# A change to a kernel

A Trainium2 kernel in raw Bass. Each change is traced through the code before it is run; then its result is given, and at the end why.

## The inputs

From the reference program:

~~~python
D_MODEL = 1024
BATCH = 1
SEQ = 256
DEPTH = 2
MEM_LEN = 256
CONV_CH = D_MODEL // 4
CONV_WIDTH = 31
CONV_PAD = (CONV_WIDTH - 1) // 2
DIFF_HEADS = 4
DIFF_W = D_MODEL // 2
DIFF_DV = DIFF_W // DIFF_HEADS
DIFF_DH = DIFF_DV // 2
DIFF_QK_W = DIFF_HEADS * 2 * DIFF_DH
MEM_HEADS = 4
MEM_W = D_MODEL // 4
MEM_DH = MEM_W // MEM_HEADS
MIX_W = CONV_CH + DIFF_W + MEM_W
IN_W = 2 * CONV_CH + 2 * DIFF_QK_W + DIFF_W + MEM_W
D_FF = 4 * D_MODEL
N_BUCKETS = 32
MAX_DISTANCE = 128
Q_BLOCK = 128
ALPHA = (2.0 * DEPTH) ** 0.25
BETA = (8.0 * DEPTH) ** -0.25
LN_EPS = 1e-5
DEPTH_2 = 1
CHUNK = 64
EPS = 1e-6
ATTN_HEADS = 16
HEAD_DIM = 64
Q_RANK = 256
KV_RANK = 128
IDX_HEADS = 16
IDX_DIM = 64
TOPK_MAX = 256
NUM_BUCKETS = 32
D_INNER = 2 * D_MODEL
SSD_HEADDIM = 64
SSD_HEADS = D_INNER // SSD_HEADDIM
SSD_GROUPS = 8
D_STATE = 128
CONV_W = 4
CONV_DIM = D_INNER + 2 * SSD_GROUPS * D_STATE
D_FF_2 = -(-8 * D_MODEL // (3 * 256)) * 256
IN_COLS = int(sum(IN_SIZES))
def setup_inputs(seed=0):
    out = dict(first_inputs(seed))
    for name, value in second_inputs(seed + 1).items():
        if name != "x":
            out[name + "_2"] = value
    return out
def setup_inputs(seed=0):
    import zlib
    import numpy as np
    out = dict(_drawn_inputs(seed))
    spreads = {}
    factors = {'conv_b': 7.12,
     'conv_ln_g': 8.0,
     'conv_ln_b': 8.0,
     'lambda_q1': 3.715,
     'lambda_k1': 3.048,
     'lambda_q2': 4.105,
     'lambda_k2': 4.213,
     'diff_norm_g': 8.0,
     'post_norm_mix_2': 3.797,
     'pre_norm_ffn_2': 2.833,
     'post_norm_ffn_2': 4.113,
     'q_norm_2': 5.859,
     'kv_norm_2': 8.0,
     'rel_bias_2': 4.253,
     'kidx_norm_2': 6.589,
     'conv_b_2': 8.0,
     'd_skip_2': 3.568,
     'ssd_norm_2': 4.002}
    for name, (base, spread) in spreads.items():
        noise = np.random.default_rng([zlib.crc32(name.encode()), seed]).standard_normal(out[name].shape)
        drawn = base * np.exp(spread * noise) if base else spread * noise
        out[name] = __import__('jax').numpy.asarray(drawn.astype(out[name].dtype))
    for name, factor in factors.items():
        out[name] = (out[name] * factor).astype(out[name].dtype)
    return out
~~~

## The kernel

This version passes the check below. Parts that the changes do not touch are left out, as marked.

~~~python
from contextlib import ExitStack
import numpy as np
import concourse.bass as bass
from concourse import mybir
ALU = mybir.AluOpType
ACT = mybir.ActivationFunctionType
F32 = mybir.dt.float32
I32 = mybir.dt.int32
X = mybir.AxisListType.X
P = 128
T = 256
TT = T // P
D = 1024
DC = D // P
DEPTH = 2
# ... lines 16 to 20 left out
LN_EPS = 1e-5
RMS_EPS = 1e-6
RING = 3
ACCS = 4
# ... lines 25 to 35 left out
LAYER_ROWS = {"b_in": (0, 18), "conv_b": (18, 2), "conv_ln_g": (20, 2), "conv_ln_b": (22, 2), "b_out": (24, 8),
              "ln1_g": (32, 8), "ln1_b": (40, 8), "ln2_g": (48, 8), "ln2_b": (56, 8), "diff_norm_g": (64, 1),
              "conv_w": (65, 62)}
SHARED_ROWS = {"emb_ln_g": (0, 8), "emb_ln_b": (8, 8), "ada_b_2": (16, 48), "pre_norm_mix_2": (64, 8),
# ... lines 40 to 54 left out
SSD_HEADS = 32
# ... lines 56 to 80 left out
    before = 16 * DEPTH * LAYER_UNITS // RING
    return before + 16 * sum(len(BLOCK_UNITS[m]) for m in range(n % RING, n + 1, RING))
class Steps:
# ... lines 84 to 89 left out
        self.before, self.layer, self.n = self.n, layer, self.n
# ... lines 91 to 93 left out
    def mark(self, ins):
        self.n += 1
        ins.then_inc(self.semaphore, 1)
    def sync(self, back=0):
        self.engine.wait_ge(self.semaphore, self.layer * self.per_layer + self.n - back)
    def link(self, ins):
        self.mark(ins)
        self.sync()
def build(nc, a, out, stop=None):
    with ExitStack() as ctx:
# ... lines 104 to 108 left out
        ident = sb("ident", [P, P])
        sumcol = sb("sumcol", [P, 1])
        ones = sb("ones", [P, 4, P])
        pcol = sb("pcol", [P, 5, P])
# ... lines 113 to 139 left out
        lo = sb("lo", [P, 1])
# ... lines 141 to 145 left out
        posk = sb("posk", [P, 64], I32)
        posq = hid[:, 30, :].bitcast(I32)
        post = sb("post", [P, TT], I32)
        posqf = sb("posqf", [P, T])
        thr = sb("thr", [P, 64])
        postf = sb("postf", [P, TT])
        adm = sb("adm", [P, TT, T])
        per_head = sb("per_head", [P, 3, SSD_HEADS])
        expa = sb("expa", [P, SSD_HEADS])
        dskip = sb("dskip", [P, 16])
# ... lines 156 to 188 left out
        silc = sb("silc", [P, 2, DC])
# ... lines 190 to 192 left out
        prow = small[:, 0:3, :].rearrange("p a (b c) -> p (a b) c", c=P)
# ... lines 194 to 198 left out
        bn = sb("bn", [P, TT, 2, 6])
        mv = sb("mv", [P, TT, 2])
        rs0 = sb("rs0", [P, TT])
        xtok = hid[:, 0:8, :].rearrange("p a b -> p (a b)").rearrange("p (t d) -> p t d", t=TT)
        mtok = hid[:, 8:16, :].rearrange("p a b -> p (a b)").rearrange("p (t d) -> p t d", t=TT)
# ... lines 204 to 209 left out
        consts_in, x_in, mem_in, small_in, bias_out, bias_in = map(sem, (
# ... lines 211 to 213 left out
        filled = sem("filled")
        drained = sem("drained")
        act_seq, dve_seq = sem("act_seq"), sem("dve_seq")
        silc_exp = sem("silc_exp")
        ada_summed, ada_full, ada_back = sem("ada_summed"), sem("ada_full"), sem("ada_back")
        xnorm, xnorm_exp = sem("xnorm"), sem("xnorm_exp")
        le_ready, zeroed = sem("le_ready"), sem("zeroed")
# ... lines 221 to 228 left out
        h_ready, xtok_ready = sem("h_ready"), sem("xtok_ready")
# ... lines 230 to 235 left out
        pos_in, consts2_in, adm_ready = sem("pos_in"), sem("consts2_in"), sem("adm_ready")
# ... lines 237 to 239 left out
        pre_used, silu_done = sem("pre_used"), sem("silu_done")
        dt_sum, dt_exp, dt_log, da_ready = map(sem, ("dt_sum", "dt_exp", "dt_log", "da_ready"))
        cb_full, cb_free, ab_full, d_ready, dexp_ready, m_ready = map(sem, (
            "cb_full", "cb_free", "ab_full", "d_ready", "dexp_ready", "m_ready"))
        gate_used, ys_ready, zy_ready, zsq_ready, gy_ready, mix2_ready = map(sem, (
            "gate_used", "ys_ready", "zy_ready", "zsq_ready", "gy_ready", "mix2_ready"))
        xres_ready, hf_ready, fin_ready, msq_ready = map(sem, ("xres_ready", "hf_ready", "fin_ready", "msq_ready"))
        units = layer_units()
# ... lines 248 to 266 stand in the diff
                    sp.wait_ge(used, l * LAYER_UNITS + n + 1)
                    whole = a[name].rearrange("k (l n) -> l k n", l=DEPTH) if name == "ada_w_2" else a[name]
                    src = whole[bass.ds(l, 1), k0 * P:(k0 + kn) * P, c0:c0 + cn]
                    sp.dma_start(ring[:, s, 0:kn, 0:cn], src.rearrange("o (k p) n -> p (o k) n", p=P))\
                        .then_inc(loaded[s], 16)
            for n, parts in enumerate(BLOCK_UNITS):
                s = n % RING
                sp.wait_ge(used, DEPTH * LAYER_UNITS + n + 1)
                flat = ring[:, s].rearrange("p k n -> p (k n)")
                for name, k0, kn, c0, cn, at_col in parts:
                    if name == "w_uv_2":
                        sp.dma_start(flat[:, 0:1024].rearrange("p (h d) -> p h d", d=64),
                                     a[name].rearrange("h c d -> c h d")).then_inc(loaded[s], 16)
                        continue
                    src = a[name][k0 * P:(k0 + kn) * P, c0:c0 + cn].rearrange("(k p) n -> p k n", p=P)
                    dst = ring[:, s, 0:kn, at_col:at_col + cn] if cn <= UCOLS else flat[:, 0:kn * cn].rearrange("p (k n) -> p k n", n=cn)
                    sp.dma_start(dst, src).then_inc(loaded[s], 16)
            for t in range(TT):
                sp.wait_ge(out_ready, 2 * t + 2)
                sp.dma_start(out[0, t * P:(t + 1) * P, :], otok[:, t, :]).then_inc(stored, 16)
            sp.wait_ge(stored, 16 * TT)
        @block.gpsimd
        def _(pool):
            for dst, name in ((tri, "k_tri"), (lo, "k_lo"), (diff, "k_diff"), (tab2, "rel_bias_2")):
                pool.dma_start(dst[:, :], a[name]).then_inc(consts2_in, 16)
            pool.dma_start(groups[:, :, :], a["k_groups"]).then_inc(consts2_in, 16)
            for i, name in enumerate(("dt_bias_2", "a_log_2", "d_skip_2")):
                pool.dma_start(per_head[:, i, :], a[name].rearrange("(o h) -> o h", o=1).broadcast_to([P, SSD_HEADS]))\
                    .then_inc(consts2_in, 16)
            positions = a["positions_2"]
            for g in range(4):
                pool.dma_start(posk[32 * g:32 * g + 32, :], positions[:, 64 * g:64 * g + 64].broadcast_to([32, 64])).then_inc(pos_in, 16)
# ... lines 299 to 305 stand in the diff
                for t in range(TT):
# ... lines 307 to 323 stand in the diff
            act.dma_start(prow[:, 3, :], a["conv_w_2"].rearrange("t (c p) -> (t c) p", p=P)).then_inc(small_in, 16)
            act.dma_start(prow[0:32, 4, :], a["conv_b_2"].rearrange("(c p) -> c p", p=P)).then_inc(small_in, 16)
            for j in range(2):
                act.dma_start(prow[32:33, 4, 64 * j:64 * j + 64], a["kidx_norm_2"].rearrange("(o d) -> o d", o=1))\
                    .then_inc(small_in, 16)
            steps = Steps(act, act_seq, ACT_STEPS)
            act.sem_inc(drained, ACCS)
            act.sem_inc(pt_ready, 1)
            act.sem_inc(o_drained, 1)
            bank = [0]
            def full():
                act.wait_ge(filled, steps.layer * LAYER_ACCS + bank[0] + 1)
# ... lines 336 to 360 stand in the diff
                    c = 2 * j + i
                    ins = act.activation(x[:, c, :], b[:, i, :], ACT.Identity, scale=pcol[:, 2, c:c + 1],
                                         bias=pcol[:, 2, 8 + c:9 + c])
                    ins.then_inc(drained if i else x_ready, 1)
            def exponentials(i):
                act.wait_ge(nm_ready, l * STEPS + i + 1)
                for j in range(2):
                    ins = act.activation(pr[:, i % 2, j, :], lg[:, i % 2, j, :], ACT.Exp, bias=nm[:, i % 2, j:j + 1],
                                         accum_out=zz[:, i % 2, j:j + 1])
                ins.then_inc(exp_done, 1)
            def weights_back(i, n):
                act.wait_ge(t_full, l * STEPS + i + 1)
                act.activation(pt[:, i % 2, 0:n, :], ptb[:, 0:n, :], ACT.Copy).then_inc(pt_ready, 1)
            def output_back(i):
# ... lines 375 to 377 left out
                if i < DIFF_STEPS:
                    ins = act.activation(dst, pvb[:, 0, :], ACT.Identity, bias=lcol[:, 2 + h:3 + h])
                else:
                    ins = act.activation(dst, pvb[:, 0, :], ACT.Copy)
# ... lines 382 to 394 left out
            def norm_out(g0, b0, count):
                for c in range(DC):
                    act.wait_ge(yn_ready, count + c // 2 + 1)
                    act.activation(x[:, c, :], y[:, c, :], ACT.Identity, scale=pc[:, g0 + c:g0 + c + 1],
                                   bias=pc[:, b0 + c:b0 + c + 1]).then_inc(x_ready, 1)
            def statistics(which):
                b = full()
                act.activation(st[:, :, :], b[:, :, :], ACT.Copy).then_inc(drained, 1)
                act.wait_ge(var_ready, 2 * l + which + 1)
                steps.link(act.activation(stw[:, 0, :], stw[:, 0, :], ACT.Ln, bias=LN_EPS))
                act.activation(stw[:, 1, :], stw[:, 0, :], ACT.Exp, scale=-0.5).then_inc(rstd_ready, 1)
# ... lines 406 to 408 left out
            with act.Fori(0, DEPTH) as l:
                steps.begin_layers(l)
                bank[0] = 0
                def full():
                    act.wait_ge(filled, l * LAYER_ACCS + HEAD_ACCS + bank[0] + 1)
                    bank[0] += 1
                    return acc[(bank[0] - 1) % ACCS]
# ... lines 416 to 420 left out
                ins.then_inc(drained, 1)
                b = full()
                act.activation(vm, b[:, :, :], ACT.Copy).then_inc(drained, 1)
# ... lines 424 to 427 left out
                ins.then_inc(drained, 1)
# ... lines 429 to 431 left out
                ins.then_inc(drained, 1)
                for j in range(2):
# ... lines 434 to 436 left out
                    ins.then_inc(drained, 1)
                for j in range(2):
# ... lines 439 to 443 left out
                    ins.then_inc(drained, 1)
                for k in range(STEPS + 2):
                    slot(k)
                    if k < 2:
                        b = full()
                        act.activation(v[:, 2 * k:2 * k + 2, :], b[:, :, :], ACT.Copy).then_inc(drained, 1)
                    elif k < 4:
                        b = full()
                        biased(qmT[:, k - 2, :], b[:, 0, :], 14 + k).then_inc(drained, 1)
                    elif k in (4, 6, 8, 10):
                        h = (k - 4) // 2
                        b = full()
                        act.activation(rst[:, h % 2, :], b[:, 0, :], ACT.Ln, bias=LN_EPS).then_inc(drained, 1)
                        act.wait_ge(drained, l * LAYER_ACCS + HEAD_ACCS + ACCS + bank[0])
                        act.activation(rst[:, h % 2, :], rst[:, h % 2, :], ACT.Exp, scale=-0.5).then_inc(rms_ready, 1)
                    if k == 5:
                        b = full()
                        act.activation(cst[:, 0, :], b[:, 0, :], ACT.Copy).then_inc(drained, 1)
# ... lines 462 to 464 left out
                    if k == 7:
                        b = full()
                        act.activation(cst[:, 1, :], b[:, 0, :], ACT.Ln, bias=LN_EPS).then_inc(drained, 1)
                        act.wait_ge(drained, l * LAYER_ACCS + HEAD_ACCS + ACCS + bank[0])
                        act.activation(cst[:, 1, :], cst[:, 1, :], ACT.Exp, scale=-0.5).then_inc(cstat, 1)
                    if k == 9:
                        act.wait_ge(cnorm, l + 1)
                        for i in range(2):
                            ins = act.activation(ca[:, i, :], cy[:, i, :], ACT.Identity, scale=pc[:, 20 + i:21 + i],
                                                 bias=pc[:, 22 + i:23 + i])
                            steps.mark(ins)
                        steps.sync()
                        act.activation(ce, ca, ACT.Exp, scale=-1.0).then_inc(cexp, 1)
                for j in range(4):
# ... lines 479 to 481 left out
                    ins.then_inc(drained, 1)
# ... lines 483 to 486 left out
                for j in range(FC // 2):
                    b = full()
                    act.activation(hid[:, 2 * j:2 * j + 2, :], b[:, :, :], ACT.Relu).then_inc(drained, 1)
                    act.wait_ge(drained, l * LAYER_ACCS + HEAD_ACCS + ACCS + bank[0])
                    act.activation(hid[:, 2 * j:2 * j + 2, :], hid[:, 2 * j:2 * j + 2, :], ACT.Square).then_inc(h_ready, 1)
                act.wait_ge(ada_full, l + 1)
                act.activation(mod[:, bass.ds(l, 1), :].rearrange("p o c -> p (o c)"),
                               ptb[:, 0, 0:24], ACT.Copy).then_inc(ada_back, 1)
                for j in range(4):
                    b = full()
                    act.activation(y[:, 2 * j:2 * j + 2, :], b[:, :, :], ACT.Copy).then_inc(drained, 1)
# ... lines 498 to 505 left out
            def copied(dst, src, func=ACT.Copy, **more):
                act.activation(dst, src, func, **more).then_inc(drained, 1)
            def own_drain():
                act.wait_ge(drained, DONE + bank[0])
            def inverse_rms(eps=RMS_EPS):
# ... lines 511 to 513 left out
                act.activation(stw[:, 1, :], stw[:, 0, :], ACT.Exp, scale=-0.5).then_inc(rstd_ready, 1)
            def modulated(first, gain, shift):
                for c in range(DC):
                    act.wait_ge(yn_ready, first + c // 2 + 1)
                    act.activation(y[:, c, :], y[:, c, :], ACT.Identity, scale=mcol[:, gain, c:c + 1],
                                   bias=mod2[:, shift + c:shift + c + 1]).then_inc(h2_ready, 1)
            act.wait_ge(x_ready, 4 + 16 * DEPTH)
            act.wait_ge(consts2_in, 16 * 8)
            act.activation(expa[:, :], per_head[:, 1, :], ACT.Exp).then_inc(dt_exp, 1)
# ... lines 523 to 538 left out
            for i in range(2):
# ... lines 540 to 543 left out
                act.activation(latr[i], latr[i], ACT.Exp, scale=-0.5).then_inc(lat_rstd, 1)
# ... lines 545 to 560 left out
            def output_back2(i):
                act.wait_ge(o_full, DEPTH * STEPS + i + 1)
                t, j = i // 8, i % 8
                act.activation(q2[:, 2 * j:2 * j + 2, t * P:(t + 1) * P], pvb[:, :, :], ACT.Copy).then_inc(o_drained, 1)
# ... lines 565 to 586 left out
            act.activation(dte[:, :, :], dte[:, :, :], ACT.Ln, bias=1.0).then_inc(dt_log, 1)
# ... lines 588 to 602 left out
            def decays(g):
                for u in range(2):
                    act.wait_ge(d_ready, 2 * g + u + 1)
                    act.activation(dec[:, 2 * u:2 * u + 2, :], dec[:, 2 * u:2 * u + 2, :], ACT.Exp).then_inc(dexp_ready, 1)
# ... lines 607 to 645 left out
            modulated(8 * DEPTH + 8, 1, 24)
# ... lines 647 to 657 left out
            for t in range(TT):
                for j in range(2):
                    b = full()
                    act.activation(otok[:, t, 512 * j:512 * j + 512], b[:, :, :].rearrange("p a b -> p (a b)"), ACT.Copy)\
                        .then_inc(out_ready, 1)
        @block.vector
        def _(dve):
            steps = Steps(dve, dve_seq, DVE_STEPS)
            tt, ts, stt = dve.tensor_tensor, dve.tensor_scalar, dve.scalar_tensor_tensor
            dve.sem_inc(s_free, 2)
            steps.mark(dve.memset(upad[:, :, :], 0.0))
# ... lines 669 to 689 stand in the diff
            for i in range(2):
                steps.mark(tt(lpr[:, i, :], lqk[:, 2 * i, :], lqk[:, 2 * i + 1, :], ALU.mult))
            steps.sync()
            dve.tensor_reduce(le[:, 0, :, :], lpr[:, :, :].rearrange("p i (l d) -> p i l d", l=DEPTH), X, ALU.add)\
               .then_inc(le_ready, 1)
            dve.wait_ge(lam_exp, 1)
            steps.link(tt(lam[:, :, 0], le[:, 1, 1, :], le[:, 1, 0, :], ALU.subtract))
            steps.link(tt(lam[:, :, 0], lam[:, :, 0], lam[:, :, 3], ALU.subtract))
            steps.link(ts(lam[:, :, 1], lam[:, :, 0], 1.0, None, ALU.add))
            dve.wait_ge(silc_exp, 1)
# ... lines 700 to 716 stand in the diff
                    bias = bias1[:, i:i + 1, :].broadcast_to([P, 2, T])
                    ins = stt(lg[:, i % 2, :, :], scr[i % 2][:, :, :], 64 ** -0.5, bias, ALU.mult, ALU.add)
                else:
                    ins = ts(lg[:, i % 2, :, :], scr[i % 2][:, :, :], 64 ** -0.5, None, ALU.mult)
                ins.then_inc(s_free, 1)
                dve.wait_ge(s_free, l * STEPS + i + 3)
                dve.tensor_reduce(nm[:, i % 2, :], lg[:, i % 2, :, :], X, ALU.max, negate=True).then_inc(nm_ready, 1)
            def attention(i, diff=False):
                dve.wait_ge(exp_done, l * STEPS + i + 1)
                s = i % 2
                steps.link(dve.reciprocal(rz[:, s, :], zz[:, s, :]))
                if diff:
                    steps.link(tt(rz[:, s, 1:2], rz[:, s, 1:2], lc[:, 0:1], ALU.mult))
                    steps.link(ts(at[:, s, 0, :], pr[:, s, 0, :], rz[:, s, 0:1], None, ALU.mult))
                    stt(at[:, s, 0, :], pr[:, s, 1, :], rz[:, s, 1:2], at[:, s, 0, :], ALU.mult, ALU.add)\
                        .then_inc(at_ready, 1)
                else:
                    for j in range(2):
                        ins = ts(at[:, s, j, :], pr[:, s, j, :], rz[:, s, j:j + 1], None, ALU.mult)
# ... lines 736 to 738 left out
            def residual(j, value, count):
                dve.wait_ge(drained, value)
                pair = slice(2 * j, 2 * j + 2)
                stt(y[:, pair, :], x[:, pair, :], ALPHA, y[:, pair, :], ALU.mult, ALU.add).then_inc(y_ready, 1)
            def normalise(which, drained_value):
                dve.wait_ge(drained, drained_value)
                steps.link(tt(stw[:, 0, :], st[:, 0, :], st[:, 0, :], ALU.mult))
                tt(stw[:, 0, :], st[:, 1, :], stw[:, 0, :], ALU.subtract).then_inc(var_ready, 1)
                for j in range(4):
                    pair = slice(2 * j, 2 * j + 2)
                    steps.mark(tt(y[:, pair, :], y[:, pair, :], over(st[:, 0, :], 2), ALU.subtract))
                dve.wait_ge(rstd_ready, 2 * l + which + 1)
                for j in range(4):
# ... lines 752 to 757 stand in the diff
                done = l * LAYER_ACCS + HEAD_ACCS + ACCS
                dve.wait_ge(x_ready, 16 * l + 4)
                dve.wait_ge(drained, done - 0)
                steps.mark(dve.tensor_copy(pc[:, 0:127], pcol[:, bass.ds(l, 1), 0:127].rearrange("p o c -> p (o c)")))
                steps.mark(dve.tensor_copy(lc[:, :], lam[:, bass.ds(l, 1), :].rearrange("p o c -> p (o c)")))
                steps.sync()
                steps.mark(ts(lcol[:, 0:2], pc[:, 2:4], -1.0, None, ALU.mult))
                steps.mark(ts(lcol[:, 2:6], pc[:, 12:16], lc[:, 1:2], None, ALU.mult))
                steps.sync()
                ts(lcol[:, 6:7], pc[:, 64:65], lc[:, 2:3], None, ALU.mult).then_inc(cur_ready, 1)
                dve.wait_ge(drained, done + 4)
                steps.link(ts(ce, ce, 1.0, None, ALU.add))
                steps.link(dve.reciprocal(ce, ce))
                steps.link(tt(upad[:, :, PAD:PAD + T], ca, ce, ALU.mult))
                for c in range(2):
                    steps.mark(ts(cy[:, c, :], upad[:, c, 0:T], pc[:, 65 + c:66 + c], pc[:, 18 + c:19 + c], ALU.mult, ALU.add))
                for tap in range(1, TAPS):
                    for c in range(2):
# ... lines 776 to 780 left out
                        else:
                            steps.mark(ins)
                for k in range(STEPS + 1):
# ... lines 784 to 792 left out
                    if k == 5:
                        dve.wait_ge(drained, done + 14)
                        tt(cy, cy, over(cst[:, 0, :], 2), ALU.subtract).then_inc(csub, 1)
# ... lines 796 to 822 left out
            def bank_out(n):
                dve.wait_ge(drained, DONE + n)
            def times_rstd(dst, src, count):
                dve.wait_ge(rstd_ready, 2 * DEPTH + count)
                for j in range(4):
                    pair = slice(2 * j, 2 * j + 2)
                    tt(dst[:, pair, :], src[:, pair, :], over(stw[:, 1, :], 2), ALU.mult).then_inc(yn_ready, 1)
            dve.wait_ge(ada_back, DEPTH)
# ... lines 831 to 837 left out
            def bias_steps(ci):
                if ci >= 2:
                    dve.wait_ge(filled, HEAD_ACCS + DEPTH * LAYER_ACCS + 7 + 2 * (ci - 1))
                tt(steps_of[ci % 2], over(posqf[:, :], 8), thr[:, 8 * ci:8 * ci + 8].unsqueeze(2).broadcast_to([P, 8, T]),
                   ALU.is_le).then_inc(step_ready, 1)
# ... lines 843 to 852 left out
            stt(kvn[:, :], kvki[:, 0, :], pcol[:, 2, 98:99], latr[0][:, 1, :], ALU.mult, ALU.mult).then_inc(lat_ready, 1)
            dve.wait_ge(lat_rstd, 2)
            for i in range(2):
                half = slice(64 * i, 64 * i + 64)
# ... lines 857 to 891 left out
            def select(t):
# ... lines 893 to 895 left out
                src = isc
                for r in range(TOPK // 8):
# ... lines 898 to 900 left out
                    src = iwork
                steps.link(tt(adm[:, t, :], isc[:, t, :], iwork[:, t, :], ALU.is_equal))
                steps.link(ts(adm[:, t, :], adm[:, t, :], OUT, None, ALU.mult))
            def logits2(i):
                t, j = i // 8, i % 8
                dve.wait_ge(s_full, DEPTH * STEPS + i + 1)
                stt(lg[:, i % 2, :, :], scr[i % 2][:, :, :], P ** -0.5, bias2[:, t, 2 * j:2 * j + 2, :], ALU.mult, ALU.add)\
                    .then_inc(s_free, 1)
                dve.wait_ge(s_free, DEPTH * STEPS + i + 3)
# ... lines 910 to 979 left out
            def gained(j):
                dve.wait_ge(zsq_ready, j + 1)
                for i in range(2):
                    c = 2 * j + i
                    ts(ys[:, c, :], ys[:, c, :], pcol[:, 2, 99 + c:100 + c], None, ALU.mult).then_inc(gy_ready, 1)
# ... lines 985 to 990 left out
            dve.wait_ge(rstd_ready, 2 * DEPTH + 2)
# ... lines 992 to 1001 left out
            def add_normalised(count, yn, gain, dst, done_sem):
                bank_out(count)
                times_rstd(y, y, yn)
                for c in range(DC):
                    dve.wait_ge(yn_ready, 8 * DEPTH + 4 * (yn - 2) + c // 2 + 1)
# ... lines 1007 to 1010 left out
            for j in range(FC2 // 2):
                bank_out(108 + 2 * j)
                pair = slice(2 * j, 2 * j + 2)
# ... lines 1014 to 1016 left out
        def _(pe):
# ... lines 1018 to 1020 left out
            def mm(dst, w, m, start, stop):
                ins = pe.matmul(dst, w, m, start=start, stop=stop, skip_group_check=True)
                if to_release[0] and not stop:
                    to_release[0] -= 1
                    ins.then_inc(used, 1)
                return ins
            def head_bank():
                b = acc[bank[0] % ACCS]
                pe.wait_ge(drained, bank[0] + 1)
                bank[0] += 1
# ... lines 1031 to 1044 stand in the diff
                for i in range(2):
                    for t in range(TT):
                        c = 2 * j + i
                        ins = pe.transpose(b[:, i, t * P:(t + 1) * P], mtok[:, t, c * P:(c + 1) * P], ident[:, :])
                ins.then_inc(filled, 1)
            for h in range(4):
# ... lines 1051 to 1056 stand in the diff
                for i in range(2):
                    for t in range(TT):
                        c = 2 * j + i
                        ins = pe.transpose(b[:, i, t * P:(t + 1) * P], xtok[:, t, c * P:(c + 1) * P], ident[:, :])
                ins.then_inc(filled, 1)
            def scores(i):
                pe.wait_ge(s_free, l * STEPS + i + 1)
                h, t = i // 2, i % 2
                q = qT[:, h] if i < DIFF_STEPS else qmT[:, h - 4]
# ... lines 1066 to 1068 left out
            def transposes(i, pairs):
                pe.wait_ge(at_ready, l * STEPS + i + 1)
                pe.wait_ge(pt_ready, l * STEPS + i + 1)
                for j in range(pairs):
                    for kt in range(TT):
                        ins = pe.transpose(ptb[:, 2 * j + kt, :], at[:, i % 2, j, kt * P:(kt + 1) * P], ident[:, :])
# ... lines 1075 to 1087 left out
                            head = 2 * (h - 4) + j
                            ins = pe.matmul(pvb[64 * j:64 * j + 64, 0, :], vm[:, kt, 64 * head:64 * head + 64],
                                            pt[:, i % 2, 2 * j + kt, :], start=kt == 0, stop=kt == TT - 1)
                ins.then_inc(o_full, 1)
            def slot(k):
                if k < STEPS:
                    scores(k)
                if 0 <= k - 1 < STEPS:
                    transposes(k - 1, 1 if k - 1 < DIFF_STEPS else 2)
                if 0 <= k - 2 < STEPS:
                    values(k - 2)
            with pe.Fori(0, DEPTH) as l:
                bank[0] = 0
                units_done[0] = 0
                done = l * LAYER_ACCS + HEAD_ACCS
                def free_bank():
                    pe.wait_ge(drained, done + bank[0] + 1)
                    bank[0] += 1
                    return acc[(bank[0] - 1) % ACCS]
                def ready(n):
                    pe.wait_ge(drained, done + ACCS + n)
                def next_unit():
# ... lines 1110 to 1113 left out
                def features(w, tiles, moving):
                    for j in range(0, len(tiles), 2):
# ... lines 1116 to 1119 left out
                        ins.then_inc(filled, 1)
                if True:
# ... lines 1122 to 1127 left out
                    ins.then_inc(filled, 1)
# ... lines 1129 to 1134 left out
                for k in range(STEPS + 2):
# ... lines 1136 to 1142 left out
                    if k < 2:
# ... lines 1144 to 1148 left out
                        ins.then_inc(filled, 1)
# ... lines 1150 to 1157 left out
                    elif k in (4, 6, 8, 10):
# ... lines 1159 to 1161 left out
                        pe.matmul(b[:, 0, :], ones[:, 2, :], osq, start=True, stop=True).then_inc(filled, 1)
                    if k == 5:
# ... lines 1164 to 1167 left out
                        ins.then_inc(filled, 1)
                    if k == 7:
# ... lines 1170 to 1173 left out
                        ins.then_inc(filled, 1)
                    if k >= 11:
# ... lines 1176 to 1178 left out
                        for n, c in {11: ((1, 2), (2, 3)), 12: ((3, 4), (4, 0), (4, 1)), 13: ((5, 5), (5, 6), (5, 7))}[k]:
# ... lines 1180 to 1182 left out
                            for j in range(DC):
                                ins = mm(bs[j // 2][:, j % 2, :], ws[j // 4][:, c, j % 4 * P:(j % 4 + 1) * P],
                                         mixed[:, c, :], c == 2 and j % 2 == 0, c == 7)
                                if c == 7 and j % 2:
                                    ins.then_inc(filled, 1)
                        if k == 13:
                            to_release[0] += 2
                def statistics(which):
# ... lines 1191 to 1195 left out
                    ins.then_inc(filled, 1)
# ... lines 1197 to 1213 left out
                for half in range(2):
                    bs = [free_bank() for _ in range(2)]
                    for u in range(4):
                        w = next_unit()
                        for k in range(DC):
# ... lines 1219 to 1221 left out
                            for j in range(4):
                                ins = mm(bs[j // 2][:, j % 2, :], w[:, k, j * P:(j + 1) * P], hid[:, kk, :],
                                         kk == 0 and j % 2 == 0, kk == FC - 1)
                                if kk == FC - 1 and j % 2:
                                    ins.then_inc(filled, 1)
# ... lines 1227 to 1239 left out
            def mean_squares(semaphore, first, per, src, chunks, which=0, col=0, b=None, last=True):
# ... lines 1241 to 1246 left out
                if last:
                    ins.then_inc(filled, 1)
                return b
            pe.wait_ge(consts2_in, 16 * 8)
# ... lines 1251 to 1260 left out
            ins.then_inc(filled, 1)
# ... lines 1262 to 1265 left out
            ins.then_inc(filled, 1)
            to_release[0] += 1
            b = free_bank()
            pe.matmul(b[:, 0, 0:HEADS2], diff[:, :], tab2[:, :], start=True, stop=True).then_inc(filled, 1)
# ... lines 1270 to 1275 left out
            for ci in range(8):
                pe.wait_ge(step_ready, ci + 1)
                for t in range(TT):
# ... lines 1279 to 1283 left out
                    ins.then_inc(filled, 1)
# ... lines 1285 to 1288 left out
            ins.then_inc(filled, 1)
            for n in (16, 8):
                w = next_unit().rearrange("p k n -> p (k n)")
                for j in range(0, n, 2):
# ... lines 1293 to 1297 left out
                    ins.then_inc(filled, 1)
                to_release[0] += 1
            def index_scores(i):
                t, j = i // 8, i % 8
                if i == 0:
                    pe.wait_ge(s_free, DEPTH * STEPS + 2)
# ... lines 1304 to 1309 left out
            def scores2(i):
                t, j = i // 8, i % 8
                pe.wait_ge(s_free, DEPTH * STEPS + i + 1)
# ... lines 1313 to 1317 left out
            def values2(i):
                pe.wait_ge(pt_ready, DEPTH * STEPS + i + 2)
                pe.wait_ge(o_drained, DEPTH * STEPS + i + 1)
# ... lines 1321 to 1346 left out
            ins.then_inc(filled, 1)
            to_release[0] += 1
            w = next_unit().rearrange("p k n -> p (k n)")
            pe.wait_ge(o_drained, DEPTH * STEPS + STEPS2 + 1)
            for j in range(4):
                b = free_bank()
                for h in range(4 * j, 4 * j + 4):
                    half = 64 * (h % 2)
                    ins = mm(b[half:half + 64, h // 2 % 2, :], w[:, 64 * h:64 * h + 64], q2[:, h, :], True, True)
                ins.then_inc(filled, 1)
            to_release[0] += 1
            ready(57)
            for u in range(2):
# ... lines 1360 to 1363 left out
                if u == 0:
# ... lines 1365 to 1368 left out
                    mm(b[:, 1, 0:SSD_HEADS], tri[:, 0:P], da[:, 1, :], False, True).then_inc(filled, 1)
                else:
# ... lines 1371 to 1374 left out
                    ins.then_inc(filled, 1)
            pe.wait_ge(silu_done, 4)
            for t in range(TT):
                for j in range(4):
# ... lines 1379 to 1382 left out
                    ins.then_inc(filled, 1)
# ... lines 1384 to 1398 left out
            for g in range(SSD_GROUPS):
# ... lines 1400 to 1410 left out
                for q in range(4):
                    h = 4 * g + q
                    half = slice(64 * (q % 2), 64 * (q % 2) + 64)
                    mm(b[half, q // 2, :], xtok2[:, 0, 64 * h:64 * h + 64], mat[:, g % 2, q, 0:T], True, False)
                    ins = mm(b[half, q // 2, P:T], xtok2[:, 1, 64 * h:64 * h + 64], mat[:, g % 2, q, T:KEPT], False, True)
                ins.then_inc(filled, 1)
# ... lines 1417 to 1419 left out
            def long_product(src, chunks, per_unit, semaphore, per):
                bs = [free_bank() for _ in range(2)]
                for k0 in range(0, chunks, per_unit):
                    w = next_unit()
                    for k in range(min(per_unit, chunks - k0)):
                        kk = k0 + k
                        pe.wait_ge(semaphore, kk // per + 1)
                        for j in range(4):
                            ins = mm(bs[j // 2][:, j % 2, :], w[:, k, j * P:(j + 1) * P], src[:, kk, :],
                                     kk == 0 and j % 2 == 0, kk == chunks - 1)
                            if kk == chunks - 1 and j % 2:
                                ins.then_inc(filled, 1)
# ... lines 1432 to 1449 left out
            for t in range(TT):
                for j in range(2):
# ... lines 1452 to 1456 left out
                    ins.then_inc(filled, 1)
            assert to_release[0] == 0 and units_done[0] == len(BLOCK_UNITS), (to_release, units_done, bank)
def constants():
    rel = np.arange(-(T - 1), T + 1)
    half, exact = 16, 8
# ... lines 1462 to 1477 left out
    lo = np.full((32,), 1e9, np.float32)
    diff = np.zeros((32, 32), np.float32)
    lo[0], diff[b2[0], 0] = -1e9, 1
# ... lines 1481 to 1503 left out
~~~

## The check

Each version is built for the chip and then run in the instruction-level simulator with its race detector on. The run must end, and the outputs must be finite and agree with the reference within bounds. A version can fail by a data race, a semaphore race, a deadlock, NaN or inf, wrong values, a read of memory that it has not written, or a refusal by the build. The simulator fills memory that was never written with NaN and refuses most reads of bytes that still belong to an earlier tile.

## Change 1, to the kernel above

~~~diff
--- before.py
+++ after.py
@@ -248,19 +248,29 @@
         block = ctx.enter_context(nc.Block())
         def rows_of(name, dram):
             return dram.rearrange("(r p) -> r p", p=P)
+        SMALL_DMAS = 2 * len(LAYER_ROWS) + len(SHARED_ROWS) + 4
+        def layer_rows(queue, l):
+            for name, (r, n) in LAYER_ROWS.items():
+                src = a[name][l]
+                if name == "conv_w":
+                    src = src.rearrange("t (c p) -> (t c) p", p=P)
+                else:
+                    src = src.rearrange("(r p) -> r p", p=P)
+                queue.dma_start(prow[r:r + n, l, :], src).then_inc(small_in, 16)
         @block.sync
         def _(sp):
             sp.sem_inc(used, RING)
+            sp.dma_start(xtok, a["x"][0].rearrange("(t p) d -> p t d", p=P)).then_inc(x_in, 16)
+            sp.dma_start(mtok, a["mem"][0].rearrange("(t p) d -> p t d", p=P)).then_inc(mem_in, 16)
             sp.dma_start(ident[:, :], a["k_ident"]).then_inc(consts_in, 16)
             sp.dma_start(ones[:, :, :], a["k_ones"]).then_inc(consts_in, 16)
             sp.dma_start(oneh, a["k_onehot"]).then_inc(consts_in, 16)
             sp.dma_start(tab1[:, :], a["rel_bias"]).then_inc(consts_in, 16)
             sp.dma_start(lam[:, :, 2:4], a["k_lam"]).then_inc(lam_in, 16)
-            sp.dma_start(xtok, a["x"][0].rearrange("(t p) d -> p t d", p=P)).then_inc(x_in, 16)
-            sp.dma_start(mtok, a["mem"][0].rearrange("(t p) d -> p t d", p=P)).then_inc(mem_in, 16)
             for i, name in enumerate(("lambda_q1", "lambda_k1", "lambda_q2", "lambda_k2")):
                 sp.dma_start(lqk[:, i, :], a[name].rearrange("(o l) d -> o (l d)", o=1).broadcast_to([P, DEPTH * 64]))\
                     .then_inc(lam_in, 16)
+            layer_rows(sp, 1)
             with sp.Fori(0, DEPTH) as l:
                 for n, (name, k0, kn, c0, cn) in enumerate(units):
                     s = n % RING
@@ -299,7 +309,7 @@
             pool.dma_start(posq, positions.broadcast_to([P, T])).then_inc(pos_in, 16)
             for t in range(TT):
                 pool.dma_start(post[:, t:t + 1], positions[:, t * P:(t + 1) * P].rearrange("o p -> p o")).then_inc(pos_in, 16)
-            pool.wait_ge(drained, ACCS + 12)
+            pool.wait_ge(drained, ACCS + 8)
             pool.dma_start(strips[0:4 * P * 2 * T].rearrange("(h p j) -> p h j", p=P, h=4), offs).then_inc(bias_out, 16)
             pool.wait_ge(bias_out, 16)
             for h in range(4):
@@ -307,17 +317,9 @@
                     first = h * P * 2 * T + T - 1 - t * P
                     src = strips[first:first + P * (2 * T - 1)].rearrange("(p j) -> p j", p=P)[:, 0:T]
                     pool.dma_start(bias1[:, h * TT + t, :], src).then_inc(bias_in, 16)
-        SMALL_DMAS = 2 * len(LAYER_ROWS) + len(SHARED_ROWS) + 4
         @block.scalar
         def _(act):
-            for l in range(DEPTH):
-                for name, (r, n) in LAYER_ROWS.items():
-                    src = a[name][l]
-                    if name == "conv_w":
-                        src = src.rearrange("t (c p) -> (t c) p", p=P)
-                    else:
-                        src = src.rearrange("(r p) -> r p", p=P)
-                    act.dma_start(prow[r:r + n, l, :], src).then_inc(small_in, 16)
+            layer_rows(act, 0)
             for name, (r, n) in SHARED_ROWS.items():
                 src = a[name].rearrange("b (r p) -> (b r) p", p=P) if name == "c_2" else a[name].rearrange("(r p) -> r p", p=P)
                 act.dma_start(prow[r:r + n, 2, :], src).then_inc(small_in, 16)
@@ -336,25 +338,25 @@
                 bank[0] += 1
                 return acc[(bank[0] - 1) % ACCS]
             act.preload_act_table_set("natural_log_exp_and_others")
-            b = full()
-            act.activation(pcol[:, 0:2, 0:127], b[:, :, 0:127], ACT.Copy).then_inc(drained, 1)
-            for i, n in ((2, 123), (3, 128), (4, 33)):
-                b = full()
-                act.activation(pcol[:, i, 0:n], b[:, 0, 0:n], ACT.Copy).then_inc(drained, 1)
             for j in range(4):
                 b = full()
                 act.activation(memT[:, 2 * j:2 * j + 2, :], b[:, :, :], ACT.Copy).then_inc(drained, 1)
-            act.wait_ge(drained, ACCS + 2)
-            act.activation(silc[:, 0, :], pcol[:, 2, 115:123], ACT.Exp, scale=-1.0).then_inc(silc_exp, 1)
+            act.wait_ge(xnorm, 1)
+            steps.link(act.activation(rs0[:, :], mv[:, :, 1], ACT.Ln, bias=LN_EPS))
+            act.activation(rs0[:, :], rs0[:, :], ACT.Exp, scale=-0.5).then_inc(xnorm_exp, 1)
             for h in range(4):
                 b = full()
                 act.activation(offs[:, h, :], b[:, :, :], ACT.Copy).then_inc(drained, 1)
             act.wait_ge(lam_in, 16 * 5)
             act.wait_ge(le_ready, 1)
             act.activation(le[:, 1, :, :], le[:, 0, :, :], ACT.Exp).then_inc(lam_exp, 1)
-            act.wait_ge(xnorm, 1)
-            steps.link(act.activation(rs0[:, :], mv[:, :, 1], ACT.Ln, bias=LN_EPS))
-            act.activation(rs0[:, :], rs0[:, :], ACT.Exp, scale=-0.5).then_inc(xnorm_exp, 1)
+            b = full()
+            act.activation(pcol[:, 0:2, 0:127], b[:, :, 0:127], ACT.Copy).then_inc(drained, 1)
+            for i, n in ((2, 123), (3, 128), (4, 33)):
+                b = full()
+                act.activation(pcol[:, i, 0:n], b[:, 0, 0:n], ACT.Copy).then_inc(drained, 1)
+            act.wait_ge(drained, ACCS + 10)
+            act.activation(silc[:, 0, :], pcol[:, 2, 115:123], ACT.Exp, scale=-1.0).then_inc(silc_exp, 1)
             for j in range(4):
                 b = full()
                 for i in range(2):
@@ -669,21 +671,17 @@
             dve.memset(sumcol[:, :], 1.0)
             dve.memset(kiz[:, :, :], 0.0)
             dve.memset(pre[:, :, :, :], 0.0)
-            dve.wait_ge(pos_in, 16 * 7)
-            dve.wait_ge(consts2_in, 16 * 8)
-            steps.mark(dve.tensor_copy(posqf[:, :], posq))
-            steps.mark(dve.tensor_copy(thr[:, :], posk[:, :]))
+            dve.wait_ge(x_in, 16)
+            for t in range(TT):
+                for j in range(2):
+                    steps.mark(dve.bn_stats(bn[:, t, j, :], xtok[:, t, 512 * j:512 * j + 512]))
             steps.sync()
-            steps.mark(ts(thr[:, :], thr[:, :], lo[:, 0:1], None, ALU.subtract))
-            steps.mark(ts(posq, posq, 6, None, ALU.arith_shift_right))
-            steps.mark(ts(post[:, :], post[:, :], 6, None, ALU.arith_shift_right))
-            steps.sync()
-            steps.link(dve.tensor_copy(postf[:, :], post[:, :]))
             for t in range(TT):
-                steps.mark(ts(adm[:, t, :], posq, postf[:, t:t + 1], None, ALU.is_le))
-            for i in range(2):
-                half = slice(64 * i, 64 * i + 64)
-                steps.mark(dve.tensor_copy(dskip[half, :], per_head[half, 2, :].rearrange("p (c i) -> p c i", i=2)[:, :, i]))
+                ins = dve.bn_aggr(mv[:, t, :], bn[:, t, :, :].rearrange("p a b -> p (a b)"))
+            ins.then_inc(xnorm, 1)
+            dve.wait_ge(xnorm_exp, 1)
+            for t in range(TT):
+                ts(xtok[:, t, :], xtok[:, t, :], mv[:, t, 0:1], rs0[:, t:t + 1], ALU.subtract, ALU.mult).then_inc(xtok_ready, 1)
             dve.memset(kz[64:128, 0, :, :], 0.0).then_inc(zeroed, 1)
             dve.memset(kz[0:64, 1, :, :], 0.0).then_inc(zeroed, 1)
             dve.wait_ge(lam_in, 16 * 5)
@@ -700,17 +698,6 @@
             steps.link(ts(silc[:, 0, :], silc[:, 0, :], 1.0, None, ALU.add))
             steps.link(dve.reciprocal(silc[:, 0, :], silc[:, 0, :]))
             steps.link(tt(silc[:, 1, :], silc[:, 0, :], pcol[:, 2, 115:123], ALU.mult))
-            dve.wait_ge(x_in, 16)
-            for t in range(TT):
-                for j in range(2):
-                    steps.mark(dve.bn_stats(bn[:, t, j, :], xtok[:, t, 512 * j:512 * j + 512]))
-            steps.sync()
-            for t in range(TT):
-                ins = dve.bn_aggr(mv[:, t, :], bn[:, t, :, :].rearrange("p a b -> p (a b)"))
-            ins.then_inc(xnorm, 1)
-            dve.wait_ge(xnorm_exp, 1)
-            for t in range(TT):
-                ts(xtok[:, t, :], xtok[:, t, :], mv[:, t, 0:1], rs0[:, t:t + 1], ALU.subtract, ALU.mult).then_inc(xtok_ready, 1)
             def logits(i):
                 dve.wait_ge(s_full, l * STEPS + i + 1)
                 if i < DIFF_STEPS:
@@ -752,6 +739,21 @@
                     pair = slice(2 * j, 2 * j + 2)
                     steps.sync(3 - j)
                     tt(y[:, pair, :], y[:, pair, :], over(stw[:, 1, :], 2), ALU.mult).then_inc(yn_ready, 1)
+            dve.wait_ge(pos_in, 16 * 7)
+            dve.wait_ge(consts2_in, 16 * 8)
+            steps.mark(dve.tensor_copy(posqf[:, :], posq))
+            steps.mark(dve.tensor_copy(thr[:, :], posk[:, :]))
+            steps.sync()
+            steps.mark(ts(thr[:, :], thr[:, :], lo[:, 0:1], None, ALU.subtract))
+            steps.mark(ts(posq, posq, 6, None, ALU.arith_shift_right))
+            steps.mark(ts(post[:, :], post[:, :], 6, None, ALU.arith_shift_right))
+            steps.sync()
+            steps.link(dve.tensor_copy(postf[:, :], post[:, :]))
+            for t in range(TT):
+                steps.mark(ts(adm[:, t, :], posq, postf[:, t:t + 1], None, ALU.is_le))
+            for i in range(2):
+                half = slice(64 * i, 64 * i + 64)
+                steps.mark(dve.tensor_copy(dskip[half, :], per_head[half, 2, :].rearrange("p (c i) -> p c i", i=2)[:, :, i]))
             dve.wait_ge(bias_in, 16 * 8)
             with dve.Fori(0, DEPTH) as l:
                 steps.begin_layers(l)
@@ -1031,14 +1033,6 @@
                 return b
             pe.wait_ge(consts_in, 16 * 4)
             pe.wait_ge(zeroed, 2)
-            pe.wait_ge(small_in, 16 * SMALL_DMAS)
-            b = head_bank()
-            for i in range(2):
-                ins = pe.transpose(b[:, i, 0:127], prow[0:127, i, :], ident[0:127, 0:127])
-            ins.then_inc(filled, 1)
-            for i, n in ((2, 123), (3, 128), (4, 33)):
-                b = head_bank()
-                pe.transpose(b[:, 0, 0:n], prow[0:n, i, :], ident[0:n, 0:n]).then_inc(filled, 1)
             pe.wait_ge(mem_in, 16)
             for j in range(4):
                 b = head_bank()
@@ -1051,6 +1045,14 @@
                 b = head_bank()
                 pe.matmul(b[:, :, :], tab1[:, h:h + 1].broadcast_to([32, P]), oneh, start=True, stop=True)\
                   .then_inc(filled, 1)
+            pe.wait_ge(small_in, 16 * SMALL_DMAS)
+            b = head_bank()
+            for i in range(2):
+                ins = pe.transpose(b[:, i, 0:127], prow[0:127, i, :], ident[0:127, 0:127])
+            ins.then_inc(filled, 1)
+            for i, n in ((2, 123), (3, 128), (4, 33)):
+                b = head_bank()
+                pe.transpose(b[:, 0, 0:n], prow[0:n, i, :], ident[0:n, 0:n]).then_inc(filled, 1)
             pe.wait_ge(xtok_ready, TT)
             for j in range(4):
                 b = head_bank()
~~~

### Trace

1. The hunks in order.
 - Block head: `SMALL_DMAS` moves up. `layer_rows(queue, l)` is new and writes `prow[r:r + n, l, :]` with `small_in` +16 per DMA.
 - SP: the `xtok` and `mtok` loads move to the front (`x_in`, `mem_in`), and `layer_rows(sp, 1)` is added after the lambda loads.
 - Pool: `drained` threshold `ACCS + 12` becomes `ACCS + 8` before the `offs` DMA.
 - ACT queue: the loop over both layers becomes `layer_rows(act, 0)`.
 - ACT compute: order becomes `memT` (4 banks), `rs0` Ln/Exp (`xnorm`, `xnorm_exp`), `offs` (4), `le` Exp, `pcol` (4), `silc` Exp behind `ACCS + 10`.
 - DVE: the position block leaves the front. Statistics of `xtok`, the wait on `xnorm_exp` and the scaling of `xtok` take its place, ahead of the `kz` memsets.
 - DVE: the old statistics block goes, and the position block returns before `bias_in`.
 - PE: the `prow` transposes move from before the `memT` transposes to after the four bias matmuls.

2. `small_in`. `LAYER_ROWS` has 11 entries. ACT now issues 11 and SP 11, so the total is still `2 * len(LAYER_ROWS)` plus the shared and four extra DMAs. PE waits for the full sum `16 * SMALL_DMAS`, which no partial set of completions can reach. The two queues write different columns, `l = 0` and `l = 1`, of `prow`. The helper is defined before the SP body, and `a`, `prow` and `small_in` precede it. This closes at the wait for the full count.

3. `drained` thresholds. `act.sem_inc(drained, ACCS)` gives 4. The new ACT order drains `memT` as banks 1 to 4, `offs` as 5 to 8, `pcol[0:2]` as 9, `pcol[2]` as 10, `pcol[3]` as 11 and `pcol[4]` as 12. Pool's `ACCS + 8` therefore follows the last `offs` copy, and `silc`'s `ACCS + 10` follows `pcol[:, 2]`. The later `x` activations read `pcol[:, 2, c]` behind the same wait. PE's order is `mem_in` transposes (4), bias matmuls (4), `prow` transposes (1 + 3), `xtok` transposes (4), so bank numbers match on both sides: banks 1, 8, 9 and 12 carry the same content. Both counts are right.

4. Position block. Its new place is after the defs and before `dve.wait_ge(bias_in, 16 * 8)`. Pool issues 4 + 1 + 2 = 7 DMAs on `pos_in` and 5 + 3 = 8 on `consts2_in`, with no wait ahead of them, so `16 * 7` and `16 * 8` are reachable. `posq` is `hid[:, 30, :]`, while `xtok` takes rows 0:8 and `mtok` 8:16 of `hid`. The first printed ACT write that reaches row 30 is the layer's Relu, which comes after DVE work that follows the block, and syncs there count its marks. No overlap appears among printed lines.

5. New DVE front, data only. `dve.wait_ge(x_in, 16)` covers the one `xtok` DMA. Four marked `bn_stats` write `bn[:, t, j, :]`, and `steps.sync()` precedes `bn_aggr`. The last `bn_aggr` increments `xnorm`, and ACT reads `mv` behind `act.wait_ge(xnorm, 1)`. DVE reads `rs0` behind `xnorm_exp`. The bytes have writers and waits; whether the waits can all be met is a separate question.

6. Can `xnorm_exp` arrive? Its only printed increment is ACT's `act.activation(rs0[:, :], rs0[:, :], ACT.Exp, scale=-0.5).then_inc(xnorm_exp, 1)`. ACT's stream before that line is now `preload_act_table_set`, then four trips of `b = full()` with a `memT` copy, then `act.wait_ge(xnorm, 1)`. `full()` does `act.wait_ge(filled, steps.layer * LAYER_ACCS + bank[0] + 1)`. On the first trip, before any layer, it waits for `filled >= 1`. ACT cannot reach the `rs0` lines until `filled` has gone to 4.

7. Who raises `filled` to 1? The head's first increment is PE's `memT` transposes, `ins.then_inc(filled, 1)`. Ahead of their first `head_bank()` PE executes, in order, `pe.wait_ge(consts_in, 16 * 4)`, `pe.wait_ge(zeroed, 2)` and `pe.wait_ge(mem_in, 16)`. The first and third are met by SP DMAs that wait for nothing. The middle wait needs two increments of `zeroed`.

8. Who raises `zeroed`? The printed lines are `dve.memset(kz[64:128, 0, :, :], 0.0).then_inc(zeroed, 1)` and `dve.memset(kz[0:64, 1, :, :], 0.0).then_inc(zeroed, 1)`. After the change they stand below `dve.wait_ge(xnorm_exp, 1)` and the two `xtok` scalings on the same DVE stream. The earlier memsets of `sumcol`, `kiz` and `pre` carry no increment of `zeroed`. DVE holds at `xnorm_exp` with `zeroed` = 0.

9. The ring by values: DVE sits at `xnorm_exp >= 1` with 0. ACT sits at `filled >= 1` with 0. PE sits at `zeroed >= 2` with 0. `xnorm` is already 1, but ACT has not reached its wait for it. Each engine waits for an increment further along another's stream, and a wait is not passed early: the Trainium skill describes each engine as its own instruction stream with semaphores as the only link.

10. Could another printed line break the ring? The ACT head increments by `sem_inc` only `drained`, `pt_ready` and `o_drained`. DVE's `sem_inc` raises `s_free`, and SP's raises `used`. Pool raises `consts2_in` and `pos_in`, then waits for `drained` at `ACCS + 8`, which also stays at `ACCS`. Nothing supplies `filled`, `zeroed` or `xnorm_exp`. In the old order the `kz` memsets stood before `xnorm_exp`, so PE could start and ACT could advance; the move inverted that.

11. Could something fail before the hang? What runs is the DMAs, the DVE memsets, the statistics, and ACT's table preload. `xtok` is read behind its full `x_in` count, and the `prow` DMAs write disjoint places. No operand shape or memory is new, since the instructions are moved with their operands unchanged. Nothing printed trips earlier.

12. Weighing: the counts of steps 2 and 3 and the position block close. The ring DVE → ACT → PE → DVE holds on every schedule and is met in the head, before any output is stored. The forecast is a deadlock.

Verdict before the run: it deadlocks (chance of passing: 2 in 100).

### Result

The version deadlocked.

~~~text
DeadlockException: Deadlock detected!
simulate(): machine quiescent with 25 timeline(s) still parked — deadlock:
  core 0 I-1616: parked on SemWait { wait: SyncWait { sync_type: semaphore, id: 119, ant_name: Some("xnorm_exp"), wait_mode: sem_ge_imm, wait_value: Some(1), wait_reg: None }, receive_overhead_ns: 7 }
  core 0 I-3542: parked on SemWait { wait: SyncWait { sync_type: semaphore, id: 121, ant_name: Some("zeroed"), wait_mode: sem_ge_imm, wait_value: Some(2), wait_reg: None }, receive_overhead_ns: 12 }
  core 0 I-442: parked on SemWait { wait: SyncWait { sync_type: semaphore, id: 111, ant_name: Some("drained"), wait_mode: sem_ge_imm, wait_value: Some(12), wait_reg: None }, receive_overhead_ns: 8 }
  core 0 I-485: parked on SemWait { wait: SyncWait { sync_type: semaphore, id: 110, ant_name: Some("filled"), wait_mode: sem_ge_imm, wait_value: Some(1), wait_reg: None }, receive_overhead_ns: 8 }
[cut]
~~~

## Trying a fix

Steps 6 to 9 found this. The cut message ties on: DVE on `xnorm_exp` 1, ACT on `filled` 1, PE on `zeroed` 2, Pool on `drained` 12 (`ACCS + 8`). The `kz` memsets must precede DVE's `xnorm_exp` wait; placed above `x_in`, they depend on nothing.

~~~diff
--- before.py
+++ after.py
@@ -672,4 +672,6 @@
             dve.memset(kiz[:, :, :], 0.0)
             dve.memset(pre[:, :, :, :], 0.0)
+            dve.memset(kz[64:128, 0, :, :], 0.0).then_inc(zeroed, 1)
+            dve.memset(kz[0:64, 1, :, :], 0.0).then_inc(zeroed, 1)
             dve.wait_ge(x_in, 16)
             for t in range(TT):
@@ -683,6 +685,4 @@
             for t in range(TT):
                 ts(xtok[:, t, :], xtok[:, t, :], mv[:, t, 0:1], rs0[:, t:t + 1], ALU.subtract, ALU.mult).then_inc(xtok_ready, 1)
-            dve.memset(kz[64:128, 0, :, :], 0.0).then_inc(zeroed, 1)
-            dve.memset(kz[0:64, 1, :, :], 0.0).then_inc(zeroed, 1)
             dve.wait_ge(lam_in, 16 * 5)
             for i in range(2):
~~~

`zeroed` reaches 2 without any wait, so PE fills the `memT` banks, ACT reaches `xnorm` and raises `xnorm_exp`, and DVE goes on. The later head waits then follow in order, and no mark or bank count changes. The hidden risk is storage: `offs` is now written before PE reads `prow`, and the position block runs later, while some views are declared in left-out lines. That risk looks modest beside the closed ring. Chance of passing: 86 in 100.

The patched version passed the check.

The run confirms that the ring is gone and that no fault stood behind it in the simulator; the patched version was not run on a chip. The patch cures the fault and keeps the change's other moves, but both `kz` memsets again run ahead of the statistics of `xtok`. "must precede" is too strong: `pe.wait_ge(zeroed, 2)` could instead move down to just before PE's layer loop, as far as the printed lines show. The forecast's storage risk rested on left-out lines.

## Why change 1 failed

A wait is safe only if nothing ahead of the instruction that raises it, on that instruction's own engine, depends on the wait being passed. This comes from the code and the message. Before the change the `kz` memsets stood ahead of DVE's wait for the ACT result, so PE's wait for the zeros was harmless. By that rule a chip would hang as well (not run).

The trace in hindsight. Steps 6 to 9 decided it, and they hold. Pool's parked wait agrees with step 10, where `drained` "also stays at `ACCS`". The result settles step 11's question: the hang is what was reported. Step 4's claim about `hid` row 30 covers printed lines only, as it says; the patched version leaves the position block where the change put it, and it passed. The run named no second fault.

To carry over. To carry over, when work that holds waits or increments is reordered, on one engine or several, follow each wait to the instruction that raises it, then list every wait ahead of that instruction on its own engine and follow each of those in the same way, until it ends at work that waits for nothing or comes back to a wait already on the chain. Include waits such as that for `zeroed` that the diff left in place.
